# A change to a kernel

A Trainium2 kernel in Tile for eight cores. Each change is traced through the code before it is run; then its result is given, and at the end why.

## The reference

~~~python
import math
import jax, jax.numpy as jnp
from jax import lax
import numpy as np
D_MODEL = 1024
BATCH = 1
SEQ = 1024
DEPTH = 2
N_A = max(1, DEPTH // 2)
N_B = DEPTH - N_A
D_CONV = D_MODEL
CONV_K = 3
N_HEADS = 16
HEAD_DIM = D_MODEL // N_HEADS
D_ATTN = N_HEADS * HEAD_DIM
Q_BLOCK = 128
EPS = 1e-6
kernel_name = "yoco_shortconv_stickbreaking_adaln"
def rmsnorm(x, g):
    xf = x.astype(jnp.float32)
    y = xf * lax.rsqrt(jnp.mean(xf * xf, axis=-1, keepdims=True) + EPS)
    return (y * g.astype(jnp.float32)).astype(x.dtype)
def modulation(c, w, b, n):
    m = jax.nn.silu(c) @ w + b
    return jnp.split(m, n, axis=-1)
def modulated_norm(x, g, shift, scale):
    return rmsnorm(x, g) * (1.0 + scale[:, None, :]) + shift[:, None, :]
def causal_dwconv(u, w):
    return lax.conv_general_dilated(
        u, w[:, None, :].astype(u.dtype), window_strides=(1,),
        padding=[(CONV_K - 1, 0)], dimension_numbers=("NWC", "WIO", "NWC"),
        feature_group_count=u.shape[-1])
def short_conv_layer(x, c, mod_w, mod_b, norm_g, w_in, conv_w, w_out):
    shift, scale, gate = modulation(c, mod_w, mod_b, 3)
    h = modulated_norm(x, norm_g, shift, scale)
    proj = h @ w_in
    b_gate, c_gate, u, z = jnp.split(proj, 4, axis=-1)
    y = b_gate * causal_dwconv(c_gate * u, conv_w)
    y = y * jax.nn.silu(z)
    return x + gate[:, None, :] * (y @ w_out)
def stick_breaking_attention(q, k, v):
    seq = q.shape[2]
    inv_sqrt_d = 1.0 / math.sqrt(q.shape[-1])
    outs = []
    for i in range(seq // Q_BLOCK):
        q0 = i * Q_BLOCK
        kend = q0 + Q_BLOCK
        qb = q[:, :, q0:kend].astype(jnp.float32)
        kb = k[:, :, :kend].astype(jnp.float32)
        vb = v[:, :, :kend]
        z = jnp.einsum('bhqd,bhkd->bhqk', qb, kb) * inv_sqrt_d
        qpos = q0 + jnp.arange(Q_BLOCK)[:, None]
        kpos = jnp.arange(kend)[None, :]
        mask = kpos < qpos
        log_beta = jax.nn.log_sigmoid(z)
        log_1m_beta = jnp.where(mask, log_beta - z, 0.0)
        suffix = lax.cumsum(log_1m_beta, axis=3, reverse=True) - log_1m_beta
        a = jnp.where(mask, jnp.exp(log_beta + suffix), 0.0)
        outs.append(jnp.einsum('bhqk,bhkd->bhqd', a.astype(vb.dtype), vb))
    return jnp.concatenate(outs, axis=2)
def split_heads(t):
    b, s, _ = t.shape
    return t.reshape(b, s, N_HEADS, HEAD_DIM).transpose(0, 2, 1, 3)
def stick_breaking_layer(x, c, k, v, mod_w, mod_b, norm_g, w_qz, w_out):
    shift, scale, gate = modulation(c, mod_w, mod_b, 3)
    h = modulated_norm(x, norm_g, shift, scale)
    proj = h @ w_qz
    q, z = jnp.split(proj, 2, axis=-1)
    o = stick_breaking_attention(split_heads(q), k, v)
    b, _, s, _ = o.shape
    o = o.transpose(0, 2, 1, 3).reshape(b, s, D_ATTN)
    o = o * jax.nn.silu(z)
    return x + gate[:, None, :] * (o @ w_out)
def setup_float32(seed: int = 0) -> dict:
    key = jax.random.key(0)
    ks = jax.random.split(key, 20)
    D = D_MODEL
    nrm = lambda k, shape, s: jax.random.normal(k, shape, jnp.float32) * s
    return {
        "x": nrm(ks[0], (BATCH, SEQ, D), 1.0),
        "c": nrm(ks[1], (BATCH, D), 1.0),
        "a_mod_w": nrm(ks[2], (N_A, D, 3 * D), 0.02),
        "a_mod_b": nrm(ks[3], (N_A, 3 * D), 0.01),
        "a_norm_g": 1.0 + nrm(ks[4], (N_A, D), 0.02),
        "a_w_in": nrm(ks[5], (N_A, D, 4 * D_CONV), D ** -0.5),
        "a_conv_w": nrm(ks[6], (N_A, CONV_K, D_CONV), CONV_K ** -0.5),
        "a_w_out": nrm(ks[7], (N_A, D_CONV, D), D_CONV ** -0.5),
        "kv_mod_w": nrm(ks[8], (D, 2 * D), 0.02),
        "kv_mod_b": nrm(ks[9], (2 * D,), 0.01),
        "kv_norm_g": 1.0 + nrm(ks[10], (D,), 0.02),
        "w_kv": nrm(ks[11], (D, 2 * D_ATTN), D ** -0.5),
        "b_mod_w": nrm(ks[12], (N_B, D, 3 * D), 0.02),
        "b_mod_b": nrm(ks[13], (N_B, 3 * D), 0.01),
        "b_norm_g": 1.0 + nrm(ks[14], (N_B, D), 0.02),
        "b_w_qz": nrm(ks[15], (N_B, D, 2 * D_ATTN), D ** -0.5),
        "b_w_out": nrm(ks[16], (N_B, D_ATTN, D), D_ATTN ** -0.5),
        "final_norm_g": 1.0 + nrm(ks[17], (D,), 0.02),
    }
def reference_float32(x, c, a_mod_w, a_mod_b, a_norm_g, a_w_in, a_conv_w, a_w_out,
              kv_mod_w, kv_mod_b, kv_norm_g, w_kv,
              b_mod_w, b_mod_b, b_norm_g, b_w_qz, b_w_out, final_norm_g):
    k = v = None
    for layer in range(DEPTH):
        if layer < N_A:
            x = short_conv_layer(x, c, a_mod_w[layer], a_mod_b[layer], a_norm_g[layer],
                                 a_w_in[layer], a_conv_w[layer], a_w_out[layer])
        else:
            if layer == N_A:
                kv_shift, kv_scale = modulation(c, kv_mod_w, kv_mod_b, 2)
                hkv = modulated_norm(x, kv_norm_g, kv_shift, kv_scale)
                k_flat, v_flat = jnp.split(hkv @ w_kv, 2, axis=-1)
                k, v = split_heads(k_flat), split_heads(v_flat)
            j = layer - N_A
            x = stick_breaking_layer(x, c, k, v, b_mod_w[j], b_mod_b[j], b_norm_g[j],
                                     b_w_qz[j], b_w_out[j])
    return rmsnorm(x, final_norm_g)
_drawn_inputs = setup_float32
def setup_float32(seed=0):
    import zlib
    import numpy as np
    out = dict(_drawn_inputs(seed))
    spreads = {}
    factors = {'a_mod_b': 3.91,
     'a_norm_g': 3.72,
     'kv_mod_b': 8.0,
     'kv_norm_g': 8.0,
     'b_mod_b': 8.0,
     'b_norm_g': 8.0,
     'final_norm_g': 2.885}
    for name, (base, spread) in spreads.items():
        noise = np.random.default_rng([zlib.crc32(name.encode()), seed]).standard_normal(out[name].shape)
        drawn = base * np.exp(spread * noise) if base else spread * noise
        out[name] = __import__('jax').numpy.asarray(drawn.astype(out[name].dtype))
    for name, factor in factors.items():
        out[name] = (out[name] * factor).astype(out[name].dtype)
    return out
def setup_inputs():
    return {k: jnp.asarray(v).astype(jnp.bfloat16) for k, v in setup_float32(0).items()}
def reference(**inputs):
    out = reference_float32(**{k: v.astype(jnp.float32) for k, v in inputs.items()})
    return jax.tree.map(lambda v: v.astype(jnp.bfloat16), out)
~~~

## The kernel

This version passes the check below.

~~~python
from concourse import mybir, bass
AF = mybir.ActivationFunctionType
OP = mybir.AluOpType
AX = mybir.AxisListType
bf = mybir.dt.bfloat16
f16 = mybir.dt.float16
f32 = mybir.dt.float32
RG = [list(range(8))]
EPS = 1e-6
def input_shard_spec():
    ax = ("core_a", "core_b", "hbm")
    return {
        "a_mod_w": (None, None, ax),
        "a_mod_b": (None, ax),
        "kv_mod_w": (None, ax),
        "kv_mod_b": (ax,),
        "b_mod_w": (None, None, ax),
        "b_mod_b": (None, ax),
    }
def kernel(tc, ins, outs):
    nc = tc.nc
    ins = {k: t[tuple(slice(None) for _ in t.shape)] for k, t in ins.items()}
    PS = bass.MemoryType.PSUM
    with (
        tc.tile_pool(name="sb", bufs=1) as sb,
        tc.tile_pool(name="wk", bufs=2) as wk,
        tc.tile_pool(name="pbig", bufs=2, space=PS) as pbig,
        tc.tile_pool(name="pt", bufs=2, space=PS) as pt,
        tc.tile_pool(name="pm", bufs=1, space=PS) as pmm,
        tc.manual_schedule(),
    ):
        x = ins["x"][0]
        out = outs[0][0]
        queue = []
        def bulk(dst, src, depth=4):
            d = nc.sync.dma_start(out=dst, in_=src)
            if len(queue) >= depth:
                tc.add_manual_dep(
                    d.ins, queue[-depth].ins.name,
                    mybir.DependencyInfo(mybir.DependencyClass.Sync, mybir.DependencyReason.DATA),
                    reason="bounds the transfers in flight",
                )
            queue.append(d)
            return d
        def rows8(ap):
            return ap.rearrange("(a b) -> a b", b=128)
        def kxn(ap):
            return ap.rearrange("(a p) c -> p a c", p=128)
        warm0 = sb.tile([1, 1], f32, name="warm0")
        nc.vector.memset(warm0[:], 0.0)
        idle = sb.tile([128, 512], bf, name="idle")
        nc.vector.memset(idle[:], 0.0)
        vid = nc.vector.partition_id()
        nc.scalar.activation(warm0[:], warm0[:], AF.Silu)
        vecs = sb.tile([16, 128], bf, name="vecs")
        vecs2 = sb.tile([16, 128], bf, name="vecs2")
        nc.scalar.dma_start(out=vecs[0:8, :], in_=rows8(ins["c"][0]))
        bmoda = sb.tile([1, 384], bf, name="bmoda")
        nc.scalar.dma_start(out=bmoda[:], in_=ins["a_mod_b"])
        nc.scalar.dma_start(out=vecs[8:16, :], in_=rows8(ins["a_norm_g"][0]))
        wam = sb.tile([128, 8, 384], bf, name="wam", tag="s6")
        amw = kxn(ins["a_mod_w"][0])
        for k0, k1 in ((0, 3), (3, 6), (6, 8)):
            bulk(wam[:, k0:k1], amw[:, k0:k1])
        pid = nc.sync.partition_id()
        hh = (pid >> 2).with_bounds(min_val=0, max_val=1)
        g4 = (pid & 3).with_bounds(min_val=0, max_val=3)
        xtt = sb.tile([128, 4, 1024], bf, name="xtt", tag="s8x")
        xh = sb.tile([4, 1024], bf, name="xh")
        def load_x(s, j):
            bulk(xtt[:, 2 * s + j, :], x[bass.ds(hh * 256 + (512 * s + 128 * j), 128), :])
        wins = [sb.tile([128, 8, 2, 256], bf, name=f"win{i}", tag=("s8a", "s8b")[i]) for i in range(2)]
        winv = ins["a_w_in"][0].rearrange("(a p) (g c) -> p a g c", p=128, g=4)
        def load_win(i, j):
            src = (2, 1, 3, 0)[2 * i + j]
            for k0 in (0, 4):
                bulk(wins[i][:, k0:k0 + 4, j], winv[:, k0:k0 + 4, src, bass.ds(g4 * 256, 256)])
        load_x(0, 0)
        load_x(0, 1)
        load_win(0, 0)
        load_win(0, 1)
        load_x(1, 0)
        load_x(1, 1)
        nc.sync.dma_start(out=xh[0:2, :], in_=x[bass.ds(hh * 254, 2), :])
        nc.sync.dma_start(out=xh[2:4, :], in_=x[bass.ds(hh * 256 + 510, 2), :])
        cwr = sb.tile([3, 256], bf, name="cwr")
        nc.sync.dma_start(out=cwr[:], in_=ins["a_conv_w"][0][:, bass.ds(g4 * 256, 256)])
        load_win(1, 0)
        load_win(1, 1)
        wkm = sb.tile([128, 8, 640], bf, name="wkm")
        kmw = kxn(ins["kv_mod_w"])
        bmw = kxn(ins["b_mod_w"][0])
        xo = sb.tile([128, 1024], bf, name="xo")
        for s in range(4):
            nc.sync.dma_start(out=xo[32 * s:32 * s + 32, :], in_=x[bass.ds(pid * 32 + 256 * s, 32), :])
        nc.sync.dma_start(out=vecs2[0:8, :], in_=rows8(ins["kv_norm_g"]))
        nc.sync.dma_start(out=vecs2[8:16, :], in_=rows8(ins["b_norm_g"][0]))
        bmodb = sb.tile([1, 640], bf, name="bmodb")
        nc.sync.dma_start(out=bmodb[:, 0:256], in_=ins["kv_mod_b"].unsqueeze(0))
        nc.sync.dma_start(out=bmodb[:, 256:640], in_=ins["b_mod_b"])
        wao = sb.tile([128, 8, 1024], bf, name="wao", tag="s16")
        aow = kxn(ins["a_w_out"][0])
        def load_wao(o0, o1):
            for o in range(o0, o1):
                for k0 in (0, 4):
                    bulk(wao[:, k0:k0 + 4, o * 256:(o + 1) * 256], aow[:, k0:k0 + 4, o * 256:(o + 1) * 256], 3 if o > 1 else 4)
        load_wao(0, 2)
        for k0 in (0, 4):
            bulk(wkm[:, k0:k0 + 4, 0:256], kmw[:, k0:k0 + 4], 3)
        for k0, k1 in ((0, 3), (3, 6), (6, 8)):
            bulk(wkm[:, k0:k1, 256:640], bmw[:, k0:k1], 3)
        load_wao(2, 4)
        wp = sb.tile([128, 8, 4, 128], bf, name="wp")
        wqv = ins["b_w_qz"][0].rearrange("(a p) (g c) -> p a g c", p=128, g=2)
        wkv = ins["w_kv"].rearrange("(a p) (g c) -> p a g c", p=128, g=2)
        for g in (2, 0, 3, 1):
            v = wqv[:, :, g] if g < 2 else wkv[:, :, g - 2]
            for k0 in (0, 4):
                bulk(wp[:, k0:k0 + 4, g], v[:, k0:k0 + 4, bass.ds(pid * 128, 128)], 2)
        wbo = sb.tile([128, 8, 1024], bf, name="wbo")
        gfin = sb.tile([128, 256], bf, name="gfin")
        for c in range(4):
            nc.sync.dma_start(
                out=gfin[c * 32:(c + 1) * 32, :],
                in_=ins["final_norm_g"][c * 256:(c + 1) * 256].unsqueeze(0).broadcast_to([32, 256]),
            )
        ident = sb.tile([128, 128], bf, name="ident")
        nc.gpsimd.memset(ident[:], 0.0)
        nc.gpsimd.affine_select(
            out=ident[:], in_=ident[:], compare_op=OP.not_equal, fill=1.0, base=0,
            pattern=[[-1, 128]], channel_multiplier=1,
        )
        identh = sb.tile([128, 128], f16, name="identh")
        nc.gpsimd.tensor_copy(identh[:], ident[:])
        mneg = sb.tile([128, 128], bf, name="mneg")
        nc.gpsimd.memset(mneg[:], 0.0)
        nc.gpsimd.affine_select(
            out=mneg[:], in_=mneg[:], compare_op=OP.is_ge, fill=-1e30, base=-1,
            pattern=[[-1, 128]], channel_multiplier=1,
        )
        mhalf = sb.tile([128, 1], f32, name="mhalf")
        nc.gpsimd.memset(mhalf[:], -0.5)
        ones = sb.tile([128, 128], f32, name="ones")
        nc.gpsimd.memset(ones[:], 1.0)
        onesq = sb.tile([128, 128], bf, name="onesq")
        nc.gpsimd.memset(onesq[:], 1.0)
        onesb = sb.tile([128, 2], bf, name="onesb")
        nc.gpsimd.memset(onesb[:, 0:1], 1.0)
        nc.gpsimd.memset(onesb[:, 1:2], 0.0)
        zero1 = sb.tile([128, 1], f32, name="zero1")
        nc.gpsimd.memset(zero1[:], 0.0)
        quad = sb.tile([128, 4, 32], f32, name="quad")
        nc.gpsimd.tensor_tensor(quad[:, 0], ident[:, 0:32], ident[:, 32:64], OP.add)
        nc.gpsimd.tensor_tensor(quad[:, 1], ident[:, 64:96], ident[:, 96:128], OP.add)
        nc.gpsimd.tensor_tensor(quad[:, 0], quad[:, 0], quad[:, 1], OP.add)
        for c in range(1, 4):
            nc.gpsimd.tensor_copy(quad[:, c], quad[:, 0])
        def keep_warm(n):
            ps = pmm.tile([128, 512], f32, name="mm")
            for _ in range(n):
                nc.tensor.matmul(ps[:], ident[:], idle[:], start=True, stop=True)
        flags = sb.tile([128, 8], f32, name="flags")
        nc.gpsimd.memset(flags[:, 0:4], 0.0)
        nc.gpsimd.memset(flags[:, 4:8], 1.0)
        def rstd_of(ssq, n, name):
            ms = wk.tile([n, 1], f32, name=f"ms{name}")
            nc.vector.tensor_scalar(ms[:], ssq, 1.0 / 1024, EPS, op0=OP.mult, op1=OP.add)
            r = wk.tile([n, 1], f32, name=f"r{name}")
            nc.gpsimd.tensor_tensor(r[:], ms[:], mhalf[0:n, :], OP.pow)
            return r
        def hilo(src, shape, name):
            hl = sb.tile([*shape, 2], bf, name=name)
            nc.vector.tensor_copy(hl[..., 0], src)
            nc.vector.tensor_tensor(hl[..., 1], src, hl[..., 0], OP.subtract)
            return hl
        def interleave(*gens):
            gens = list(gens)
            while gens:
                gens = [g for g in gens if next(g, g) is not g]
        def opened(dsts):
            cm = tc.collective(replica_groups=RG, shared_outs=dsts, sems=len(dsts))
            cc = cm.__enter__()
            left = [len(dsts)]
            def sender(k):
                def send(src, **pattern):
                    inc = cc.remote_dma_broadcast_einops(dsts[k], src, remote_sem=cc.sems[k], **pattern)
                    cc.wait_inc(cc.sems[k], inc, acquire=[dsts[k]])
                    left[0] -= 1
                    if not left[0]:
                        cm.__exit__(None, None, None)
                return send
            return [sender(k) for k in range(len(dsts))]
        yrs = [sb.tile([128, 8, 2, 32], bf, name=f"yr{h}") for h in range(2)]
        xall = [sb.tile([128, 8, 8, 64], bf, name=f"xall{h}") for h in range(2)]
        modall = [sb.tile([128, 8, n], f32, name=f"modall{n}") for n in (3, 5)]
        send_mod1, send_mod2, send_y0, send_y1, send_x0, send_x1 = opened(
            [t[:] for t in modall] + [t[:].rearrange("p r c t -> p r (c t)") for t in yrs]
            + [t[:].rearrange("p r k t -> p r (k t)") for t in xall]
        )
        GATHER = dict(repeat="R p f -> S p R f")
        SCATTER = dict(rearrange="R p S f -> S p R f")
        vc = sb.tile([128, 38], f32, name="vc")
        fl = sb.tile([128, 1], f32, name="fl")
        nc.vector.tensor_copy(fl[:], flags[:, bass.ds(vid, 1)])
        keep_warm(5)
        pv = pt.tile([128, 64], bf, name="t")
        nc.tensor.transpose(pv[:, 0:8], vecs[0:8, :], ident[0:8, 0:8])
        sc = sb.tile([128, 8], f32, name="sc")
        nc.scalar.activation(sc[:], pv[:, 0:8], AF.Silu)
        sc2 = hilo(sc[:], [128, 8], "sc2")
        keep_warm(3)
        def modulate(w, nblk, bias, name, send, ps):
            for j in range(nblk):
                for k in range(8):
                    nc.tensor.matmul(ps[:, j, :], w[:, k, j * 128:(j + 1) * 128], sc2[:, k, :], start=(k == 0), stop=False)
                nc.tensor.matmul(
                    ps[:, j, :], bias[0:1, j * 128:(j + 1) * 128], onesb[0:1, :], start=False, stop=True
                )
                yield
            m = sb.tile([128, nblk], f32, name=name)
            nc.vector.tensor_reduce(m[:], ps[:], axis=AX.X, op=OP.add)
            send(m[:], **GATHER)
        for _ in modulate(wam, 3, bmoda, "moda", send_mod1, pt.tile([128, 3, 2], f32, name="t")):
            pass
        moda = modall[0][:].rearrange("p r j -> p (r j)")
        gsa = sb.tile([128, 8], f32, name="gsa")
        sha = moda[:, 0:8]
        gatea = moda[:, 16:24]
        hT = sb.tile([128, 8, 516], bf, name="hT", tag="s8h")
        def normed(rows, n):
            junk = wk.tile([n, 1024], bf, name="junk")
            ssq = wk.tile([n, 1], f32, name="ssqx")
            nc.scalar.activation(junk[:], rows, AF.Square, accum_out=ssq[:])
            r = wk.tile([n, 1], f32, name="rx")
            nc.gpsimd.tensor_scalar(r[:], ssq[:], 1024 * EPS, None, op0=OP.add)
            nc.gpsimd.tensor_tensor(r[:], r[:], mhalf[0:n, :], OP.pow)
            xn = wk.tile([n, 1024], bf, name="xn")
            nc.vector.tensor_scalar(xn[:], rows, r[:], 32.0, op0=OP.mult, op1=OP.mult)
            return xn
        def modulated(dst, src, k):
            if k < 4:
                nc.scalar.activation(dst, src, AF.Identity, scale=gsa[:, k:k + 1], bias=sha[:, k:k + 1])
            else:
                nc.vector.tensor_scalar(dst, src, gsa[:, k:k + 1], sha[:, k:k + 1], op0=OP.mult, op1=OP.add)
        def transposed_x(p, xn):
            for k in range(8):
                nc.tensor.transpose(p[:, k], xn[:, k * 128:(k + 1) * 128], ident[:])
        xoT = sb.tile([128, 8, 128], bf, name="xoT")
        cu = sb.tile([128, 2, 2, 258], bf, name="cu")
        x1T = [sb.tile([128, 8, 64], f32, name=f"x1T{h}") for h in range(2)]
        x1hl = []
        def proj_a(ps, i, js, s, cbs=(0, 1)):
            for cb in cbs:
                for n, k in enumerate((4, 0, 5, 1, 6, 2, 7, 3)):
                    for j in ((js,) if isinstance(js, int) else js):
                        nc.tensor.matmul(
                            ps[:, cb * 256:cb * 256 + 256] if isinstance(js, int) else ps[:, j, cb * 256:cb * 256 + 256], wins[i][:, k, j, cb * 128:cb * 128 + 128],
                            hT[:, k, 4 + s * 256:260 + s * 256], start=(n == 0), stop=(n == 7),
                        )
        def halo():
            ph = pmm.tile([128, 2, 2, 4], f32, name="po")
            for j in range(2):
                for cb in range(2):
                    for k in range(8):
                        nc.tensor.matmul(
                            ph[:, j, cb, :], wins[0][:, k, j, cb * 128:cb * 128 + 128], hT[:, k, 0:4],
                            start=(k == 0), stop=(k == 7),
                        )
            uh = sb.tile([128, 2, 4], f32, name="uh")
            nc.vector.tensor_copy(uh[:], ph[:, 0])
            ch = sb.tile([128, 2, 4], f32, name="ch")
            nc.vector.tensor_tensor(ch[:], ph[:, 1], uh[:], OP.mult)
            nc.vector.tensor_scalar(cu[:, 0, :, 0:2], ch[:, :, 0:2], fl[:], None, op0=OP.mult)
            nc.vector.tensor_copy(cu[:, 1, :, 0:2], ch[:, :, 2:4])
        cvs = [sb.tile([128, 2, 256], f32, name=f"cv{s}") for s in range(2)]
        def conv(s, j, cbs=(0, 1)):
            for cb in cbs:
                w, src, acc = vc[:, 32 + 2 * j + cb:33 + 2 * j + cb], cu[:, s, cb, j:j + 256], cvs[s][:, cb]
                if j == 2:
                    nc.vector.tensor_scalar(acc, src, w, None, op0=OP.mult)
                else:
                    nc.vector.scalar_tensor_tensor(acc, src, w, acc, OP.mult, OP.add)
        def gated_z(s, sz):
            csz = wk.tile([128, 512], f32, name="csz")
            nc.vector.tensor_tensor(csz[:], cvs[s][:].rearrange("p a b -> p (a b)"), sz[:], OP.mult)
            return csz
        def gated_c(s, p1):
            u = wk.tile([128, 512], f32, name="u")
            nc.scalar.copy(u[:], p1[:, 0])
            nc.vector.tensor_tensor(
                cu[:, s, :, 2:258], p1[:, 1].rearrange("p (a b) -> p a b", a=2), u[:].rearrange("p (a b) -> p a b", a=2), OP.mult
            )
        def gated_block(s, cb, p):
            u = wk.tile([128, 256], f32, name="ub", tag="u")
            nc.scalar.copy(u[:], p[:, 0])
            nc.vector.tensor_tensor(cu[:, s, cb, 2:258], p[:, 1], u[:], OP.mult)
        def proj_uc(p, s, cb, j):
            for n, k in enumerate((4, 0, 5, 1, 6, 2, 7, 3)):
                nc.tensor.matmul(
                    p[:, j], wins[0][:, k, j, cb * 128:cb * 128 + 128], hT[:, k, 4 + s * 256:260 + s * 256],
                    start=(n == 0), stop=(n == 7),
                )
        def silu_z(p2):
            sz = wk.tile([128, 512], f32, name="sz")
            nc.scalar.activation(sz[:], p2[:], AF.Silu)
            return sz
        last_y = [None]
        def send_y(s, p2, csz, send):
            y = wk.tile([128, 8, 2, 32], bf, name="y", tag="k1")
            last_y[0] = nc.vector.tensor_tensor(
                y[:], p2[:].rearrange("p (c S t) -> p S c t", c=2, S=8), csz[:].rearrange("p (c S t) -> p S c t", c=2, S=8), OP.mult
            )
            send(y[:].rearrange("p r c t -> p r (c t)"), **SCATTER)
        def out_a(px, s, half):
            yr = yrs[s]
            for o in range(4):
                for k in range(8):
                    nc.tensor.matmul(
                        px[:, o, :], wao[:, k, (half * 4 + o) * 128:(half * 4 + o + 1) * 128],
                        yr[:].rearrange("p (a g) c t -> p g c a t", a=2)[:, k // 2, k % 2], start=(k == 0), stop=(k == 7)
                    )
        sqs = [sb.tile([128, 8, 64], bf, name=f"sq{s}") for s in range(2)]
        def residual(px, s, half):
            o = slice(half * 4, half * 4 + 4)
            x1 = x1T[s]
            for j in range(4):
                k = half * 4 + j
                nc.vector.scalar_tensor_tensor(
                    x1[:, k], px[:, j], gatea[:, k:k + 1], xoT[:, k, s * 64:(s + 1) * 64], OP.mult, OP.add
                )
            nc.scalar.activation(sqs[s][:, o], x1[:, o], AF.Square)
        def rstd_1(s):
            pss = pt.tile([64, 1], f32, name="t")
            for k in range(8):
                nc.tensor.matmul(pss[:], sqs[s][:, k, :], onesb[:, 0:1], start=(k == 0), stop=(k == 7))
            return rstd_of(pss[:], 64, "1")
        def spread(r):
            dg = wk.tile([64, 64], f32, name="dg")
            nc.vector.tensor_scalar(dg[:], ident[0:64, 0:64], r[:], None, op0=OP.mult)
            prb = pt.tile([128, 64], f32, name="t")
            nc.tensor.matmul(prb[:], ones[0:64, :], dg[:], start=True, stop=True)
            return prb
        last_xn1 = [None]
        def send_x(s, prb, send):
            xn1 = wk.tile([128, 8, 64], bf, name="xn1", tag="k1")
            last_xn1[0] = nc.vector.tensor_tensor(xn1[:], x1T[s][:], prb[:].unsqueeze(1).broadcast_to([128, 8, 64]), OP.mult)
            send(xn1[:].rearrange("p k t -> p (k t)"), **GATHER)
        keep_warm(5)
        p0a = pt.tile([128, 4, 256], bf, name="t")
        p0b = pt.tile([128, 4, 256], bf, name="t")
        xn0 = normed(xtt[:, 0, :], 128)
        xn1 = normed(xtt[:, 1, :], 128)
        pv2 = pmm.tile([128, 64], bf, name="po")
        nc.tensor.transpose(pv2[:, 0:16], vecs[0:16, :], ident[0:16, 0:16])
        nc.vector.tensor_copy(vc[:, 8:16], pv2[:, 8:16])
        for j, xn in ((0, xn0), (1, xn1)):
            for k in (4, 0, 5, 1, 6, 2, 7, 3):
                p = p0a if k < 4 else p0b
                nc.tensor.transpose(p[:, k % 4, j * 128:j * 128 + 128], xn[:, k * 128:(k + 1) * 128], ident[:])
        keep_warm(3)
        nc.vector.scalar_tensor_tensor(gsa[:], moda[:, 8:16], 1.0, vc[:, 8:16], OP.add, OP.mult)
        for k in range(8):
            modulated(hT[:, k, 4:260], (p0a if k < 4 else p0b)[:, k % 4, :], k)
        xn2 = normed(xtt[:, 2, :], 128)
        xn3 = normed(xtt[:, 3, :], 128)
        xnh = normed(xh[:], 4)
        p1 = pbig.tile([128, 2, 512], f32, name="big")
        proj_a(p1, 0, (0, 1), 0)
        gated_c(0, p1)
        p2 = pt.tile([128, 8, 128], bf, name="t")
        transposed_x(p2, xn2)
        p3 = pt.tile([128, 8, 128], bf, name="t")
        transposed_x(p3, xn3)
        ph = pmm.tile([128, 8, 4], bf, name="po")
        for k in range(8):
            nc.tensor.transpose(ph[:, k, :], xnh[:, k * 128:(k + 1) * 128], ident[0:4, 0:4])
        hh1 = sb.tile([128, 8, 4], f32, name="hh1")
        nc.vector.tensor_tensor(hh1[:], ph[:], gsa[:].unsqueeze(2).broadcast_to([128, 8, 4]), OP.mult)
        nc.vector.tensor_tensor(hT[:, :, 0:4], hh1[:], sha.unsqueeze(2).broadcast_to([128, 8, 4]), OP.add)
        pv3 = pmm.tile([128, 64], bf, name="mm")
        for cb in range(2):
            nc.tensor.transpose(pv3[:, cb * 4:cb * 4 + 3], cwr[:, cb * 128:(cb + 1) * 128], ident[0:3, 0:3])
        nc.vector.tensor_copy(vc[:, 32:38].rearrange("p (j c) -> p c j", c=2), pv3[:, 0:8].rearrange("p (c j) -> p c j", c=2)[:, :, 0:3])
        pz = pbig.tile([128, 512], f32, name="big")
        proj_a(pz, 1, 0, 0)
        for j, p in ((0, p2), (1, p3)):
            for k in range(8):
                dst, src = hT[:, k, 260 + 128 * j:388 + 128 * j], p[:, k, :]
                if j == 0:
                    nc.scalar.activation(dst, src, AF.Identity, scale=gsa[:, k:k + 1], bias=sha[:, k:k + 1])
                else:
                    nc.vector.tensor_scalar(dst, src, gsa[:, k:k + 1], sha[:, k:k + 1], op0=OP.mult, op1=OP.add)
        sz0 = silu_z(pz)
        conv(0, 2)
        halo()
        conv(0, 1)
        conv(0, 0)
        pb = pmm.tile([128, 512], f32, name="mm")
        proj_a(pb, 1, 1, 0)
        csz = gated_z(0, sz0)
        send_y(0, pb, csz, send_y0)
        p1 = [pbig.tile([128, 2, 256], f32, name="big") for _ in range(2)]
        for j in range(2):
            proj_uc(p1[0], 1, 0, j)
        gated_block(1, 0, p1[0])
        po = pt.tile([128, 8, 128], bf, name="t")
        for k in range(8):
            nc.tensor.transpose(po[:, k, :], xo[:, k * 128:(k + 1) * 128], ident[:])
        nc.scalar.copy(xoT[:], po[:])
        pv4 = pt.tile([128, 64], bf, name="t")
        nc.tensor.transpose(pv4[:, 0:16], vecs2[:], ident[0:16, 0:16])
        nc.vector.tensor_copy(vc[:, 16:32], pv4[:, 0:16])
        px0 = [pmm.tile([128, 4, 64], f32, name="mm")]
        mods = modulate(wkm, 5, bmodb, "mod2", send_mod2, pmm.tile([128, 5, 2], f32, name="po"))
        next(mods)
        next(mods)
        out_a(px0[0], 0, 0)
        conv(1, 2, (0,))
        conv(1, 1, (0,))
        conv(1, 0, (0,))
        residual(px0[0], 0, 0)
        proj_uc(p1[1], 1, 1, 0)
        px0.append(pt.tile([128, 4, 64], f32, name="t"))
        out_a(px0[1], 0, 1)
        residual(px0[1], 0, 1)
        mod2 = modall[1]
        mkv = sb.tile([128, 16], f32, name="mkv")
        mb = sb.tile([128, 24], f32, name="mb")
        gsk = sb.tile([128, 8], f32, name="gsk")
        gsb = sb.tile([128, 8], f32, name="gsb")
        for _ in mods:
            pass
        r0 = rstd_1(0)
        nc.vector.tensor_copy(mkv[:].rearrange("p (r j) -> p r j", j=2), mod2[:, :, 0:2])
        nc.vector.tensor_copy(mb[:].rearrange("p (r j) -> p r j", j=3), mod2[:, :, 2:5])
        nc.vector.scalar_tensor_tensor(gsk[:], mkv[:, 8:16], 1.0, vc[:, 16:24], OP.add, OP.mult)
        nc.vector.scalar_tensor_tensor(gsb[:], mb[:, 8:16], 1.0, vc[:, 24:32], OP.add, OP.mult)
        proj_uc(p1[1], 1, 1, 1)
        wpf = sb.tile([128, 4, 8, 128], bf, name="wpf")
        def fold_p(eng, g, k0, k1):
            for k in range(k0, k1):
                scale = (gsb if g < 2 else gsk)[:, k:k + 1]
                if eng is nc.scalar:
                    eng.mul(wpf[:, g, k], wp[:, k, g], scale)
                else:
                    eng.tensor_scalar(wpf[:, g, k], wp[:, k, g], scale, None, op0=OP.mult)
        fold_p(nc.scalar, 2, 0, 4)
        prb0 = spread(r0)
        send_x(0, prb0, send_x0)
        fold_p(nc.gpsimd, 2, 4, 8)
        gated_block(1, 1, p1[1])
        conv(1, 2, (1,))
        conv(1, 1, (1,))
        conv(1, 0, (1,))
        pz = pbig.tile([128, 512], f32, name="big")
        proj_a(pz, 1, 0, 1)
        sz1 = silu_z(pz)
        nc.scalar.activation(warm0[:], warm0[:], AF.Sigmoid)
        shk = hilo(mkv[:, 0:8], [128, 8], "shk")
        shb = hilo(mb[:, 0:8], [128, 8], "shb")
        csz = gated_z(1, sz1)
        pb = pmm.tile([128, 512], f32, name="mm")
        proj_a(pb, 1, 1, 1)
        send_y(1, pb, csz, send_y1)
        fold_p(nc.scalar, 0, 0, 4)
        fold_p(nc.vector, 0, 4, 8)
        dgk = sb.tile([128, 8, 128], bf, name="dgk")
        def gate_diagonals(k0, k1):
            for k in range(k0, k1):
                nc.vector.tensor_scalar(dgk[:, k], ident[:], mb[:, 16 + k:17 + k], None, op0=OP.mult)
        grow = sb.tile([128, 1024], bf, name="grow")
        b2 = sb.tile([128, 4], f32, name="b2")
        def load_wbo(k0, k1, after):
            for k in range(k0, k1):
                d = nc.sync.dma_start(out=wbo[:, k], in_=ins["b_w_out"][0][k * 128:(k + 1) * 128, :])
                tc.add_manual_dep(
                    d.ins, after.ins.name,
                    mybir.DependencyInfo(mybir.DependencyClass.Sync, mybir.DependencyReason.DATA),
                    reason="keeps the exchange first",
                )
        load_wbo(0, 4, last_y[0])
        def shifted(gs):
            pb2 = pbig.tile([128, 4, 2], f32, name="big")
            for g in gs:
                for k in range(8):
                    nc.tensor.matmul(pb2[:, g, :], wp[:, k, g, :], (shb if g < 2 else shk)[:, k, :], start=(k == 0), stop=(k == 7))
            for g in gs:
                nc.vector.tensor_reduce(b2[:, g:g + 1], pb2[:, g:g + 1, :], axis=AX.X, op=OP.add)
        def gate_rows():
            pg = pbig.tile([128, 8, 128], f32, name="big")
            for k in range(8):
                nc.tensor.matmul(pg[:, k, :], onesq[:], dgk[:, k], start=True, stop=True)
            nc.scalar.copy(grow[:, 0:512], pg[:, 0:4].rearrange("p a b -> p (a b)"))
            nc.scalar.copy(grow[:, 512:1024], pg[:, 4:8].rearrange("p a b -> p (a b)"))
        nfold = [0]
        def fold(eng, n):
            for _ in range(n):
                if nfold[0] < 16:
                    k, c = nfold[0] // 2, nfold[0] % 2
                    nfold[0] += 1
                    w = wbo[:, k, c * 512:(c + 1) * 512]
                    eng.tensor_tensor(w, w, grow[:, c * 512:(c + 1) * 512], OP.mult)
        qkv = sb.tile([128, 2, 1024], bf, name="qkv")
        qT, kT = qkv[:, 0, :], qkv[:, 1, :]
        vT = sb.tile([128, 1025], f16, name="vT")
        nc.gpsimd.memset(vT[:, 0:1], 0.0)
        dvT = sb.tile([128, 1024], f16, name="dvT")
        dv = sb.tile([128, 8, 128], f16, name="dv")
        zs = sb.tile([128, 1024], f32, name="zs")
        ps_z, sgz = {}, {}
        def project(ps, h, g):
            cols = slice(h * 512, h * 512 + 512)
            for k in range(8):
                if k == 4:
                    yield
                rhs = xall[h][:, :, k, :].rearrange("p r (a t) -> p a r t", a=2)
                nc.tensor.matmul(ps[:], wpf[:, g, k, :], rhs, start=(k == 0), stop=(k == 7))
            bias = b2[:, g:g + 1]
            if g == 0:
                nc.scalar.activation(qT[:, cols], ps[:], AF.Identity, bias=bias)
            elif g == 2:
                nc.scalar.activation(kT[:, cols], ps[:], AF.Identity, bias=bias)
            elif g == 3:
                c0 = h * 512
                nc.scalar.activation(vT[:, c0 + 1:c0 + 513], ps[:], AF.Identity, bias=bias)
            else:
                ps_z[h], sgz[h] = ps, wk.tile([128, 512], f32, name="sgz", tag="u")
                nc.scalar.activation(sgz[h][:], ps[:], AF.Sigmoid, bias=bias)
        def turn_v(h):
            c0 = h * 512
            p = pt.tile([128, 4, 128], f16, name="t")
            for j in range(4):
                nc.tensor.transpose(p[:, j, :], dvT[:, c0 + j * 128:c0 + (j + 1) * 128], identh[:])
            nc.scalar.copy(dv[:, h * 4:h * 4 + 4, :], p[:])
        sbuf = [sb.tile([128, 2, 1024], f32, name=f"sbuf{i}", tag=("s8a", "s8b")[i]) for i in range(2)]
        Pt = sb.tile([128, 3, 2, 1024], f16, name="Pt", tag="s8x")
        aTb = sb.tile([128, 2, 2, 8, 128], f16, name="aTb", tag="s8h")
        falls = sb.tile([128, 4, 8, 256], bf, name="falls", tag="s16")
        gTs = [sb.tile([128, 8, 32], bf, name=f"gT{h}") for h in range(4)]
        grs = [sb.tile([128, 8, 32], bf, name=f"gr{h}") for h in range(4)]
        ORDER = (3, 2, 5, 4, 7, 6, 1, 0)
        def weigh(i):
            u = ORDER.index(i)
            n = 128 * (i + 1)
            zt = [pbig.tile([128, 1024], f32, name="big") for _ in range(2)]
            for c0 in range(0, n, 512):
                c1 = min(n, c0 + 512)
                last = c1 == n
                for e in range(2):
                    rows = slice(e * 64, e * 64 + 64)
                    nc.tensor.matmul(zt[e][:, c0:c1], qT[rows, i * 128:(i + 1) * 128], kT[rows, c0:c1], start=True, stop=not last)
                if last:
                    for e in range(2):
                        nc.tensor.matmul(zt[e][:, n - 128:n], ident[:], mneg[:], start=False, stop=True)
            for e in range(2):
                nc.scalar.activation(sbuf[u % 2][:, e, 0:n], zt[e][:, 0:n], AF.Sigmoid, scale=-0.125)
        def stick(i, e):
            u = ORDER.index(i)
            n = 128 * (i + 1)
            P, s = Pt[:, u % 3, e, 0:n], sbuf[u % 2][:, e, 0:n]
            nc.vector.tensor_tensor_scan(P[:, ::-1], s[:, ::-1], zero1[:].broadcast_to([128, n]), 1.0, OP.mult, OP.add)
            nc.gpsimd.affine_select(
                out=P[:, n - 128:n], in_=P[:, n - 128:n], compare_op=OP.is_ge, fill=0.0, base=-1,
                pattern=[[-1, 128]], channel_multiplier=1,
            )
        def turn(i):
            u = ORDER.index(i)
            for e in range(2):
                P = Pt[:, u % 3, e, :]
                p = pt.tile([128, 8, 128], f16, name="t")
                for j in range(i + 1):
                    nc.tensor.transpose(p[:, j, :], P[:, j * 128:(j + 1) * 128], identh[:])
                nc.scalar.copy(aTb[:, u % 2, e, 0:i + 1, :], p[:, 0:i + 1, :])
        def apply(i):
            u = ORDER.index(i)
            po = pmm.tile([128, 128], f32, name="po")
            nc.tensor.matmul(po[:], identh[:], vT[:, i * 128:(i + 1) * 128], start=True, stop=False)
            for j in range(i + 1):
                for e in range(2):
                    rows = slice(e * 64, e * 64 + 64)
                    nc.tensor.matmul(po[rows, :], dv[:, j, rows], aTb[:, u % 2, e, j, :], start=False, stop=(j == i))
            pos[i] = po
        pos = {}
        def gate(i):
            po = pos.pop(i)
            S0 = (i % 2) * 4
            nc.vector.tensor_tensor(
                gTs[i // 2][:, S0:S0 + 4, :], po[:].rearrange("p (S t) -> p S t", t=32),
                zs[:, i * 128:(i + 1) * 128].rearrange("p (S t) -> p S t", t=32), OP.mult,
            )
        senders = []
        def finish(n, slot):
            s, a = n // 2, n % 2
            gr = grs[n]
            fall = falls[:, n]
            ps = (pbig if slot == "big" else pmm).tile([128, 256], f32, name=slot)
            for k in range(8):
                for c in range(4):
                    nc.tensor.matmul(
                        ps[c * 32:c * 32 + 32, :], gr[:, k, :], wbo[:, k, c * 256:c * 256 + 256], start=(k == 0), stop=False,
                        tile_position=(0, c * 32),
                    )
            for j in range(2):
                for q in range(2):
                    for c in range(4):
                        nc.tensor.matmul(
                            ps[c * 32:c * 32 + 32, j * 128:(j + 1) * 128], x1hl[s][:, c * 2 + j, a * 32:a * 32 + 32, q], ident[:],
                            start=False, stop=(j == 1 and q == 1), tile_position=(0, c * 32),
                        )
            junk = wk.tile([128, 256], bf, name="junk2", tag="junk")
            ssq = wk.tile([128, 1], f32, name="ssqf")
            nc.scalar.activation(junk[:], ps[:], AF.Square, accum_out=ssq[:])
            yield
            pss = pt.tile([128, 1], f32, name="t")
            nc.tensor.matmul(pss[:], quad[:].rearrange("p a b -> p (a b)"), ssq[:], start=True, stop=True)
            r = rstd_of(pss[:], 128, "f")
            yield
            fin = wk.tile([128, 256], bf, name="fin")
            nc.vector.scalar_tensor_tensor(fin[:], ps[:], r[:], gfin[:], OP.mult, OP.mult)
            senders[4 + n](fin[:], **GATHER)
            ov = out.rearrange("(n r t) f -> n t r f", n=4, r=8)
            for c in range(4):
                (nc.scalar if n == 0 and c % 2 else nc.sync).dma_start(
                    out=ov[n, :, :, c * 256:(c + 1) * 256], in_=fall[c * 32:c * 32 + 32],
                )
        parts = {}
        px1 = []
        def step(op, arg):
            i = int(arg[0]) if arg else 0
            if op == "P":
                key = arg[0:2]
                if key not in parts:
                    parts[key] = project(pmm.tile([128, 512], f32, name=arg[3:]), i, int(arg[1]))
                next(parts[key], None)
            elif op == "B":
                shifted([int(c) for c in arg])
            elif op == "w":
                fold_p(nc.scalar if arg[3] == "a" else nc.vector, i, int(arg[1]), int(arg[2]))
            elif op == "O":
                if i == 0:
                    px1[:] = [pt.tile([128, 4, 64], f32, name="t") for _ in range(2)]
                out_a(px1[i], 1, i)
                residual(px1[i], 1, i)
            elif op == "R":
                px1.append(rstd_1(1))
            elif op == "Q":
                send_x(1, spread(px1.pop()), send_x1)
                load_wbo(4, 8, last_xn1[0])
                senders.extend(opened([g[:] for g in grs] + [falls[:, n] for n in range(4)]))
            elif op == "h":
                x1hl.append(hilo(x1T[i][:], [128, 8, 64], f"x1hl{i}"))
            elif op == "d":
                gate_diagonals(i * 4, i * 4 + 4)
            elif op == "E":
                gate_rows()
            elif op == "D":
                c0 = i * 512
                nc.vector.tensor_tensor(dvT[:, c0:c0 + 512], vT[:, c0:c0 + 512], vT[:, c0 + 1:c0 + 513], OP.subtract)
            elif op == "S":
                nc.vector.scalar_tensor_tensor(zs[:, i * 512:i * 512 + 512], ps_z[i][:], b2[:, 1:2], sgz[i][:], OP.add, OP.mult)
            elif op == "V":
                turn_v(i)
            elif op == "Z":
                weigh(i)
            elif op == "C":
                stick(i, int(arg[1]))
            elif op == "T":
                turn(i)
            elif op == "A":
                apply(i)
            elif op == "g":
                gate(i)
            elif op == "X":
                senders[i](gTs[i][:], **SCATTER)
            elif op == "F":
                if i not in parts:
                    parts[i] = finish(i, arg[2:])
                next(parts[i], None)
            elif op == "K":
                keep_warm(i)
            elif op == "G":
                fold(nc.gpsimd, 1)
        plan = """B20 P02apo P02bpo O0 P00amm O1 P00bmm R h0 w304d w348a d0 d1 Q P03apo E B31 P03bpo w108d P01amm
            P01bmm Z3 C31 C30 Z2 D0 S0 G G C20 C21 V0 T3 h1 P12amm P12bmm A3 P10amm T2 g3 P10bmm Z5 A2 C50 g2
            C51 P13amm P13bmm  X1 Z4 D1 V1 P11amm P11bmm C41 T5 C40 S1 Z7 A5 C70 g5 G G G Z6 C71 T4 A4 G G Z1 g4
            T7 C60 C61 A7 G G G G G G G G G X2 F10mm T6 C11 C10 F11mm g7 F12mm Z0 C00 T1 A6 g6 F20big C01 A1 T0
            X3 g1 A0 g0 X0 F21big F30mm F00big F22big F31mm F01big F32mm F02big"""
        for st in plan.split():
            step(st[0], st[1:])
~~~

## The check

Each version is built for the chip and then run in the instruction-level simulator with its race detector on. The run must end, and the outputs must be finite and agree with the reference within bounds. A version can fail by a data race, a semaphore race, a deadlock, NaN or inf, wrong values, a read of memory that it has not written, or a refusal by the build. The simulator fills memory that was never written with NaN and refuses most reads of bytes that still belong to an earlier tile. Tile gives a tile its slot at its first write; tiles of one tag take their slots in the order in which the code first writes them, while other ready work may be reordered; a deadlock over slots is found when the kernel is built.

## Change 1, to the kernel above

~~~diff
--- before.py
+++ after.py
@@ -42,6 +42,13 @@
                 )
             queue.append(d)
             return d
+        def load_after(dst, src, after):
+            d = nc.sync.dma_start(out=dst, in_=src)
+            tc.add_manual_dep(
+                d.ins, after.ins.name,
+                mybir.DependencyInfo(mybir.DependencyClass.Sync, mybir.DependencyReason.DATA),
+                reason="keeps the exchange first",
+            )
         def rows8(ap):
             return ap.rearrange("(a b) -> a b", b=128)
         def kxn(ap):
@@ -113,10 +120,12 @@
         wp = sb.tile([128, 8, 4, 128], bf, name="wp")
         wqv = ins["b_w_qz"][0].rearrange("(a p) (g c) -> p a g c", p=128, g=2)
         wkv = ins["w_kv"].rearrange("(a p) (g c) -> p a g c", p=128, g=2)
-        for g in (2, 0, 3, 1):
+        def wp_source(g, k0):
             v = wqv[:, :, g] if g < 2 else wkv[:, :, g - 2]
+            return v[:, k0:k0 + 4, bass.ds(pid * 128, 128)]
+        for g in (2, 0):
             for k0 in (0, 4):
-                bulk(wp[:, k0:k0 + 4, g], v[:, k0:k0 + 4, bass.ds(pid * 128, 128)], 2)
+                bulk(wp[:, k0:k0 + 4, g], wp_source(g, k0), 2)
         wbo = sb.tile([128, 8, 1024], bf, name="wbo")
         gfin = sb.tile([128, 256], bf, name="gfin")
         for c in range(4):
@@ -248,7 +257,7 @@
         xoT = sb.tile([128, 8, 128], bf, name="xoT")
         cu = sb.tile([128, 2, 2, 258], bf, name="cu")
         x1T = [sb.tile([128, 8, 64], f32, name=f"x1T{h}") for h in range(2)]
-        x1hl = []
+        x1hl = {}
         def proj_a(ps, i, js, s, cbs=(0, 1)):
             for cb in cbs:
                 for n, k in enumerate((4, 0, 5, 1, 6, 2, 7, 3)):
@@ -430,12 +439,14 @@
         gsb = sb.tile([128, 8], f32, name="gsb")
         for _ in mods:
             pass
+        keep_warm(1)
         r0 = rstd_1(0)
         nc.vector.tensor_copy(mkv[:].rearrange("p (r j) -> p r j", j=2), mod2[:, :, 0:2])
         nc.vector.tensor_copy(mb[:].rearrange("p (r j) -> p r j", j=3), mod2[:, :, 2:5])
         nc.vector.scalar_tensor_tensor(gsk[:], mkv[:, 8:16], 1.0, vc[:, 16:24], OP.add, OP.mult)
         nc.vector.scalar_tensor_tensor(gsb[:], mb[:, 8:16], 1.0, vc[:, 24:32], OP.add, OP.mult)
         proj_uc(p1[1], 1, 1, 1)
+        keep_warm(1)
         wpf = sb.tile([128, 4, 8, 128], bf, name="wpf")
         def fold_p(eng, g, k0, k1):
             for k in range(k0, k1):
@@ -447,6 +458,9 @@
         fold_p(nc.scalar, 2, 0, 4)
         prb0 = spread(r0)
         send_x(0, prb0, send_x0)
+        for g in (3, 1):
+            for k0 in (0, 4):
+                load_after(wp[:, k0:k0 + 4, g], wp_source(g, k0), last_xn1[0])
         fold_p(nc.gpsimd, 2, 4, 8)
         gated_block(1, 1, p1[1])
         conv(1, 2, (1,))
@@ -472,12 +486,7 @@
         b2 = sb.tile([128, 4], f32, name="b2")
         def load_wbo(k0, k1, after):
             for k in range(k0, k1):
-                d = nc.sync.dma_start(out=wbo[:, k], in_=ins["b_w_out"][0][k * 128:(k + 1) * 128, :])
-                tc.add_manual_dep(
-                    d.ins, after.ins.name,
-                    mybir.DependencyInfo(mybir.DependencyClass.Sync, mybir.DependencyReason.DATA),
-                    reason="keeps the exchange first",
-                )
+                load_after(wbo[:, k], ins["b_w_out"][0][k * 128:(k + 1) * 128, :], after)
         load_wbo(0, 4, last_y[0])
         def shifted(gs):
             pb2 = pbig.tile([128, 4, 2], f32, name="big")
@@ -538,7 +547,7 @@
         falls = sb.tile([128, 4, 8, 256], bf, name="falls", tag="s16")
         gTs = [sb.tile([128, 8, 32], bf, name=f"gT{h}") for h in range(4)]
         grs = [sb.tile([128, 8, 32], bf, name=f"gr{h}") for h in range(4)]
-        ORDER = (3, 2, 5, 4, 7, 6, 1, 0)
+        ORDER = (3, 2, 1, 0, 7, 6, 5, 4)
         def weigh(i):
             u = ORDER.index(i)
             n = 128 * (i + 1)
@@ -646,9 +655,8 @@
             elif op == "Q":
                 send_x(1, spread(px1.pop()), send_x1)
                 load_wbo(4, 8, last_xn1[0])
-                senders.extend(opened([g[:] for g in grs] + [falls[:, n] for n in range(4)]))
             elif op == "h":
-                x1hl.append(hilo(x1T[i][:], [128, 8, 64], f"x1hl{i}"))
+                x1hl[i] = hilo(x1T[i][:], [128, 8, 64], f"x1hl{i}")
             elif op == "d":
                 gate_diagonals(i * 4, i * 4 + 4)
             elif op == "E":
@@ -671,6 +679,8 @@
             elif op == "g":
                 gate(i)
             elif op == "X":
+                if not senders:
+                    senders.extend(opened([g[:] for g in grs] + [falls[:, n] for n in range(4)]))
                 senders[i](gTs[i][:], **SCATTER)
             elif op == "F":
                 if i not in parts:
@@ -680,10 +690,10 @@
                 keep_warm(i)
             elif op == "G":
                 fold(nc.gpsimd, 1)
-        plan = """B20 P02apo P02bpo O0 P00amm O1 P00bmm R h0 w304d w348a d0 d1 Q P03apo E B31 P03bpo w108d P01amm
-            P01bmm Z3 C31 C30 Z2 D0 S0 G G C20 C21 V0 T3 h1 P12amm P12bmm A3 P10amm T2 g3 P10bmm Z5 A2 C50 g2
-            C51 P13amm P13bmm  X1 Z4 D1 V1 P11amm P11bmm C41 T5 C40 S1 Z7 A5 C70 g5 G G G Z6 C71 T4 A4 G G Z1 g4
-            T7 C60 C61 A7 G G G G G G G G G X2 F10mm T6 C11 C10 F11mm g7 F12mm Z0 C00 T1 A6 g6 F20big C01 A1 T0
-            X3 g1 A0 g0 X0 F21big F30mm F00big F22big F31mm F01big F32mm F02big"""
+        plan = """w304a B20 P02apo w048a w348d P02bpo d1 O0 d0 O1 w104d P00amm P00bmm B31 R P03apo E Q P03bpo G Z3
+            P01amm h1 D0 G G V0 Z2 w148d C31 G C30 C21 G P01bmm S0 Z1 P10apo P10bpo C10 C20 G T3 h0 Z0 C11 G
+            P12amm P12bmm G A3 C00 T2 G g3 Z7 C01 T1 A2 g2 G P13amm C70 P13bmm G Z6 C71 T0 G P11amm X1 D1 G A1 G
+            g1 P11bmm T7 C60 A0 V1 S1 g0 G X0 C61 G Z5 F10mm Z4 C50 F11mm A7 C51 g7 F12mm T6 C40 T5 F00mm A6 C41
+            g6 X3 F01mm T4 F02mm A5 g5 A4 g4 X2 F30mm F31mm F20big F32mm F21big F22big"""
         for st in plan.split():
             step(st[0], st[1:])
~~~

### Trace

1. The diff, hunk by hunk.
 - `load_after` is a helper: a sync-queue DMA plus a manual dependency.
 - `wp_source` replaces the inline slice; only g=2,0 of `wp` go through `bulk`.
 - `x1hl` becomes a dict.
 - Two `keep_warm(1)` are added (PSUM tag `mm`), one after the `mods` loop and one after `proj_uc(p1[1], 1, 1, 1)`.
 - `wp` g=3,1 are loaded after `send_x(0, ...)`.
 - `load_wbo` uses the helper.
 - `ORDER` becomes (3,2,1,0,7,6,5,4), which alters the slots `u%3`.
 - `opened(...)` for `grs` and `falls` moves from Q to the first X.
 - `h` stores by key.
 - The plan string is new.

2. Late `wp` loads. Is `last_xn1[0]` still None? `send_x(0, prb0, send_x0)` stands directly before the loop and assigns it. Source `v[:, k0:k0+4, bass.ds(pid*128,128)]` and destination `wp[:, k0:k0+4, g]` are both [128,4,128], and `pid` is used on the sync queue it came from. Could the sync queue block itself? The DMA waits for `xn1` of half 0, which needs `prb0` and `x1T[0]`; every sync load those rest on is issued earlier. The later `load_wbo(0,4,last_y[0])` merely follows. No cycle. The first readers of g=3 and g=1 are w304a, w348d, w104d, w148d and B31, all in the plan, after the loads. B20 reads only g=2,0. Closed.

3. `keep_warm(1)`. The pool has one `mm` slot. Its previous tile is `px0[0]`, last read by `residual(px0[0], 0, 0)`, earlier in the code. The next is the second keep_warm tile, then `pb`. Neither keep_warm tile has a reader to wait for. `ident` and `idle` were written at the start. Closed.

4. Folds against projections. w304a and w348d fill g=3 in halves; P03a (k 0–3) and P03b (k 4–7) come later. For g=1, w104d precedes P01amm, which stops at `if k == 4: yield`; w148d precedes P01bmm. For g=0, the prefix still runs `fold_p(nc.scalar, 0, 0, 4)` and `fold_p(nc.vector, 0, 4, 8)`, so w048a rewrites blocks 4–7 on another engine. Is that a race? Tile tracks the write after write, the values are the same product, and P00 reads afterwards. It is redundant only. B20 precedes P02b and P00b; B31 precedes P03b and P01b, so each bias is ready. The d1 and d0 steps both precede E.

5. Tags `t` and `mm`/`po` in the opening of the plan. O0 creates two `t` tiles, first written at O0 and O1; R takes a third use after `residual` frees the first, and Q pops the rstd that R appended. `po`: P02 whole, P03 whole, P10 whole, then A3. `mm`: P00 whole, then P01, which stays live in `ps_z[0]` until S0. After P01bmm comes S0, and the next `mm` is P12. P11 stays live until S1; between P11amm and S1 only `po`, `t` and vector work stands, and F10mm follows S1. No slot cycle.

6. Half dependencies. Z3, Z2, Z1 and Z0 need P00 and P02: present. Z7 comes after P10a/b and P12a/b. D0 follows P03b and V0 follows D0, before A3. P13 then D1 then V1 precede A7. D1 reads `vT[512]`, written by the half-0 projection as its last column. S0 precedes g3; S1 precedes g7.

7. `sbuf[u%2]`, now with u: 3→0, 2→1, 1→2, 0→3, 7→4, 6→5, 5→6, 4→7. Slot 0: Z3, then C31 and C30 before Z1; C10 and C11 before Z7; C70 and C71 before Z5. Slot 1: C21 and C20 before Z0; C00 and C01 before Z6; C60 and C61 before Z4. Each C stands after its own Z (C10 after Z1, C40 after Z4). Closed.

8. `Pt[u%3]`. Slot 0: T3 before C00, T0 before C50. Slot 1: T2 before C70, T7 before C40. Slot 2: T1 before C60. Is each T after both its C? T3 after C31, C30; T2 after C21, C20; T1 after C10, C11; T0 after C00, C01; T7 after C70, C71; T6 after C60, C61; T5 after C50, C51; T4 after C40 and C41, the latter just before g6. Closed.

9. `aTb[u%2]`. Slot 0: A3 before T1, A1 before T7, A7 before T5. Slot 1: A2 before T0, A0 before T6, A6 before T4. Each A follows its T. The `po` tiles run A3 g3, A2 g2, A1 g1, A0 g0, A7 g7, A6 g6, A5 g5, A4 g4, one at a time, as a single slot needs.

10. Sends. X1 follows g3 and g2; X0 follows g1 and g0; X3 follows g7 and g6; X2 follows g5 and g4. `senders` is empty only at X1, so `opened` runs once. Does the later opening leave peers writing into `wao`, which shares tag `s16` with `falls`? The last reads of `wao` are in O1, well ahead of X1, and the opening is now later than it was. The first collective's sixth send is Q, before X1, so its exit precedes. The handshake inside `tc.collective` is not printed. Each `finish` starts after its X, whose `cc.wait_inc(... acquire=[dsts[k]])` stands in the send.

11. Fold of `wbo`: it must run 16 times before F10mm. Counting G: line 1 gives 1; line 2 gives 6 (total 7); line 3 gives 7 (total 14); line 4 gives one after g0 and one after C61, total 16, then Z5 and F10mm. E wrote `grow` and Q issued the loads of `wbo` 4–7 before the first G. Closed exactly.

12. Finishes. F10–F12 end before F00mm; F02mm before F30mm; n=2 uses `big` after Z4, the last weigh. At most one `ssqf` is live at a time, and bufs is 2. Each n gets three steps, so all eight sends and all outputs occur. `x1hl[0]` and `x1hl[1]` are written by h0 and h1, both before F10; with a list, h1 first would have swapped halves, and the dict key prevents it.

13. In-order cycles. ACT's Z4 sigmoid waits for C61, which stands earlier on the vector queue than C50; C50 waits for the Z5 sigmoid, earlier on ACT. F10 on PE waits for the sixteenth G, after C61's select on gpsimd, which needs only Z6. A0 waits for g1, earlier on vector than g0. No wait points backward. SBUF tiles are the same in shape and number.

14. Weighing: no fault was found. The riskiest new access is the reuse of `Pt` and `aTb` under the new `ORDER`, closed by T before C and A before T in the plan. The unseen collective opening is the remaining doubt. The forecast is a pass.

Verdict before the run: it passes the check (chance of passing: 90 in 100).

### Result

The version passed the check.

## Why change 1 passed

A near version gave wrong values:

~~~text
AssertionError: relative error 1.363996e+00 > 2e-2
assert 1.3639958355092061 < 0.02
~~~

From that version to this one:

~~~diff
--- before.py
+++ after.py
@@ -258,5 +258,5 @@
         cu = sb.tile([128, 2, 2, 258], bf, name="cu")
         x1T = [sb.tile([128, 8, 64], f32, name=f"x1T{h}") for h in range(2)]
-        x1hl = []
+        x1hl = {}
         def proj_a(ps, i, js, s, cbs=(0, 1)):
             for cb in cbs:
@@ -656,7 +656,6 @@
                 send_x(1, spread(px1.pop()), send_x1)
                 load_wbo(4, 8, last_xn1[0])
-                senders.extend(opened([g[:] for g in grs] + [falls[:, n] for n in range(4)]))
             elif op == "h":
-                x1hl.append(hilo(x1T[i][:], [128, 8, 64], f"x1hl{i}"))
+                x1hl[i] = hilo(x1T[i][:], [128, 8, 64], f"x1hl{i}")
             elif op == "d":
                 gate_diagonals(i * 4, i * 4 + 4)
@@ -681,4 +680,6 @@
                 gate(i)
             elif op == "X":
+                if not senders:
+                    senders.extend(opened([g[:] for g in grs] + [falls[:, n] for n in range(4)]))
                 senders[i](gTs[i][:], **SCATTER)
             elif op == "F":
~~~

The new plan runs `h1` before `h0`, while `finish` reads `x1hl[s]` with `s = n // 2`. The entry at `s` must therefore hold `x1T[s]` whichever is built first. `x1hl[i] = hilo(x1T[i][:], ...)` on a dict ensures this. In the kernel before the change the list was safe because its plan ran `h0` before `h1`.

The near version has this plan but still appends to a list: entry 0 then holds the split of `x1T[1]`, entry 1 that of `x1T[0]`. Each `finish` adds the other half's residual to its rows through the matmul with `x1hl[s]`. Every read finds written bytes of the right shape, so no NaN follows; the values are finite and wrong, as `relative error 1.363996e+00` reports. The rule comes from the code: `append` indexes by call order, the reader by half.

The near version also opens the last collective in Q. The earlier kernel did so too and passed, and the last reads of `wao`, which shares `s16` with `falls`, come in O1, before Q. That placement is the unlikely source of the error, though a run with it alone changed was not made. The other new orders hold in the code: T before the C that reuses `Pt`, A before the T that reuses `aTb`, and sixteen G before `F10mm`.

The trace in hindsight. The forecast was right. Step 12 decided it: "with a list, h1 first would have swapped halves, and the dict key prevents it" is exactly the near version's failure. Recounted: G is 1, 6, 7 and 2 on the first four of the plan's five lines, sixteen in all; the `ORDER` slots in steps 7 to 9 agree with the code. Step 13 is false in "needs only Z6": C61 also writes `Pt` slot 2 and must wait for T1's transposes of e=1. T1 stands earlier in the plan, so no cycle arises. Step 5 is too narrow in "only `po`, `t` and vector work stands": X1 and two G on gpsimd also stand between `P11amm` and S1, but none of them takes an `mm` tile, so its conclusion holds. Step 10 left the collective's opening handshake unseen; the run settles that the later opening passes the simulator, and says nothing about the chip.

To carry over. When a plan that drives the build is reordered, check each container filled by `append` and read by a fixed index: the entry must be keyed by what it holds, or the fill order must stay as it was.
